# A change to a kernel

A Trainium2 kernel in raw Bass. Each change is traced through the code before it is run; then its result is given, and at the end why.

## The inputs

From the reference program:

~~~python
D_MODEL = 1024
BATCH = 1
SEQ = 256
DEPTH = 2
EPS = 1e-6
RET_HEADS = 4
RET_DK = 128
RET_DV = 128
RET_CHUNK = 128
ROPE_BASE = 10000.0
DA_PATTERNS = ((128, 1), (512, 4), (2048, 16))
DA_HEADS_PER_GROUP = 4
DA_HEADS = DA_HEADS_PER_GROUP * len(DA_PATTERNS)
DA_DH = 64
ML_HEADS = 4
ML_DK = 64
ML_DV = 128
ML_CHUNK = 128
ML_CONV = 4
D_FF = 2816
N_EXPERTS = 8
TOP_K = 2
D_FF_EXPERT = 3584
SPLIT_SIZES = (RET_HEADS * RET_DK, RET_HEADS * RET_DK, RET_HEADS * RET_DV, RET_HEADS * RET_DV,
               DA_HEADS * DA_DH, DA_HEADS * DA_DH, DA_HEADS * DA_DH,
               ML_HEADS * ML_DK, ML_HEADS * ML_DK, ML_HEADS * ML_DV, ML_HEADS * ML_DV, ML_HEADS, ML_HEADS,
               D_MODEL, D_MODEL, D_MODEL)
P_IN = sum(SPLIT_SIZES)
kernel_name = 'hybrid_gated_retention_dilattn_mlstm_moe'
_drawn_inputs = setup_inputs
def setup_inputs(seed: int = 0) -> dict:
    key = jax.random.key(seed)
    ks = jax.random.split(key, 24)
    f32 = jnp.float32
    def nrm(k, shape, scale):
        return jax.random.normal(k, shape, f32) * scale
    n_dense = (DEPTH + 1) // 2
    n_moe = DEPTH // 2
    ret_w = RET_HEADS * RET_DV
    da_out = DA_HEADS_PER_GROUP * DA_DH
    ml_w = ML_HEADS * ML_DV
    return {
        'x': nrm(ks[0], (BATCH, SEQ, D_MODEL), 1.0),
        'norm1_w': 1.0 + nrm(ks[1], (DEPTH, D_MODEL), 0.05),
        'w_in': nrm(ks[2], (DEPTH, D_MODEL, P_IN), D_MODEL ** -0.5),
        'ret_norm_w': 1.0 + nrm(ks[3], (DEPTH, ret_w), 0.05),
        'da_q_norm_w': 1.0 + nrm(ks[4], (DEPTH, DA_DH), 0.05),
        'da_k_norm_w': 1.0 + nrm(ks[5], (DEPTH, DA_DH), 0.05),
        'ml_conv_w': nrm(ks[6], (DEPTH, ML_CONV, 2 * ML_HEADS * ML_DK), ML_CONV ** -0.5),
        'ml_i_bias': nrm(ks[7], (DEPTH, ML_HEADS), 0.1),
        'ml_f_bias': jnp.linspace(3.0, 6.0, ML_HEADS, dtype=f32)[None, :] + nrm(ks[8], (DEPTH, ML_HEADS), 0.1),
        'ml_norm_w': 1.0 + nrm(ks[9], (DEPTH, ml_w), 0.05),
        'w_br_ret': nrm(ks[10], (DEPTH, ret_w, D_MODEL), ret_w ** -0.5),
        'w_br_da': nrm(ks[11], (DEPTH, da_out, D_MODEL), da_out ** -0.5),
        'w_br_ml': nrm(ks[12], (DEPTH, ml_w, D_MODEL), ml_w ** -0.5),
        'w_out': nrm(ks[13], (DEPTH, D_MODEL, D_MODEL), D_MODEL ** -0.5),
        'norm2_w': 1.0 + nrm(ks[14], (DEPTH, D_MODEL), 0.05),
        'ffn_w_gate': nrm(ks[15], (n_dense, D_MODEL, D_FF), D_MODEL ** -0.5),
        'ffn_w_up': nrm(ks[16], (n_dense, D_MODEL, D_FF), D_MODEL ** -0.5),
        'ffn_w_down': nrm(ks[17], (n_dense, D_FF, D_MODEL), D_FF ** -0.5),
        'moe_w_router': nrm(ks[18], (n_moe, D_MODEL, N_EXPERTS), D_MODEL ** -0.5),
        'moe_b_router': nrm(ks[19], (n_moe, N_EXPERTS), 0.01),
        'moe_w_gate': nrm(ks[20], (n_moe, N_EXPERTS, D_MODEL, D_FF_EXPERT), D_MODEL ** -0.5),
        'moe_w_up': nrm(ks[21], (n_moe, N_EXPERTS, D_MODEL, D_FF_EXPERT), D_MODEL ** -0.5),
        'moe_w_down': nrm(ks[22], (n_moe, N_EXPERTS, D_FF_EXPERT, D_MODEL), D_FF_EXPERT ** -0.5),
    }
def setup_inputs(seed=0):
    import zlib
    import numpy as np
    out = dict(_drawn_inputs(seed))
    spreads = {}
    factors = {'da_q_norm_w': 7.983, 'da_k_norm_w': 4.295, 'ml_i_bias': 64.0, 'moe_b_router': 3.716}
    for name, (base, spread) in spreads.items():
        noise = np.random.default_rng([zlib.crc32(name.encode()), seed]).standard_normal(out[name].shape)
        drawn = base * np.exp(spread * noise) if base else spread * noise
        out[name] = __import__('jax').numpy.asarray(drawn.astype(out[name].dtype))
    for name, factor in factors.items():
        out[name] = (out[name] * factor).astype(out[name].dtype)
    return out
~~~

## The kernel

This version passes the check below. Parts that the changes do not touch are left out, as marked.

~~~python
from contextlib import ExitStack
import math
import numpy as np
import concourse.bass as bass
from concourse import mybir
F32 = mybir.dt.float32
F32R = mybir.dt.float32r
I32 = mybir.dt.int32
ALU = mybir.AluOpType
ACT = mybir.ActivationFunctionType
AX = mybir.AxisListType.X
P = 128
D = 1024
KD = D // P
S = 256
TT = S // P
DEPTH = 2
# ... lines 18 to 21 left out
GH, DH = 4, 64
NH = NG * GH
MH, MDK, MDV = 4, 64, 128
TAPS = 4
FF = 2816
NE, FE = 8, 3584
C = 512
# ... lines 29 to 34 stand in the diff
IN_GATES = IN_MV + 2 * MH * MDV
IN_G = IN_GATES + 2 * MH
# ... lines 37 to 42 left out
Z_G = Z_MO + MH * MDV
ZW = Z_G + 3 * D
RING_A, RING_B, RING_L = 2, 6, 3
ROUND = 6
N_LOOP = 8
N_G = 6
A_SLOTS = 2 + 2 * N_LOOP + 6 + 2 * N_G + 2 + 1 + 2 + 4
F_CHUNKS = FF // C
F_SLOTS = 6 * (F_CHUNKS + 1)
# ... lines 52 to 58 left out
ITEMS = NE + EXTRA
# ... lines 60 to 65 left out
    at = 0
# ... lines 67 to 75 left out
def build(nc, a):
    with ExitStack() as ctx:
# ... lines 78 to 81 left out
        def over(place, name, shape, dt, at=0):
            return nc.alloc_sbuf_tensor_at("sb_" + name, shape, dt, offset=home[place] + at)
        def sem(name):
            return ctx.enter_context(nc.semaphore(name))
# ... lines 86 to 92 left out
        hhi = sb("hhi", [P, KD, S], F32R)
        hlo = sb("hlo", [P, KD, S], F32R)
        ahi = sb("ahi", [P, 4, S], F32R)
        alo = sb("alo", [P, 4, S], F32R)
        w1 = sb("w1", [P, TT * D])
        w2 = sb("w2", [P, GH * BLK])
        w4a = sb("w4a", [P, 4, S + TAPS - 1])
        w4b = sb("w4b", [P, 4, S])
        rows = sb("rows", [MH, 3, S])
        st = sb("st", [P, 448])
        root = sb("root", [P, 128])
        eid = sb("eid", [1, 16], I32)
        ps = ctx.enter_context(nc.psum_tensor("ps", [P, 8, 512], F32))
# ... lines 106 to 112 left out
        def par(name, at, n=1):
            return small[:, SMALL[name][0] + at:SMALL[name][0] + at + n]
        zf = z[:, :, :].rearrange("p t n -> p (t n)")
        ident, tri, ones, iota = con("ident"), con("tri"), con("ones"), con("iota")
# ... lines 117 to 119 left out
        mlmask = con("mlmask")
# ... lines 121 to 127 stand in the diff
        mss, mrs, mden = stat(52, 8), stat(60, 8), stat(68, 8)
        dss = stat(76, 48).rearrange("p (t n) -> p t n", t=TT)
        drs = stat(124, 48).rearrange("p (t n) -> p t n", t=TT)
# ... lines 131 to 145 left out
        ssh = stat(436, 2 * TT).rearrange("p (h t) -> p h t", h=2)
        blk2 = w2[:, :].rearrange("p (h n) -> p h n", h=4)
# ... lines 148 to 154 stand in the diff
        rowt = w2[0:MH, :].rearrange("p (r s) -> p r s", s=S)
        ringb = zf[:, 0:RING_B * SLOT].rearrange("p (r n) -> p r n", r=RING_B)
        spare = zf[:, RING_B * SLOT:]
        y_sb = z[:, :, Z_G:Z_G + D]
        act_sb = spare[:, 0:TT * C].rearrange("p (t n) -> p t n", t=TT)
        sil_sb = spare[:, TT * C:2 * TT * C].rearrange("p (t n) -> p t n", t=TT)
        at = 2 * TT * C
# ... lines 162 to 167 stand in the diff
        split = sem("split")
        narrow_hi, narrow_lo = sem("narrow_hi"), sem("narrow_lo")
        total_in, mean_ok, root_ok, half_ok = sem("total_in"), sem("mean_ok"), sem("root_ok"), sem("half_ok")
        used = sem("used")
        ident_in, consts_in, x_in, out_done = sem("ident_in"), sem("consts_in"), sem("x_in"), sem("out_done")
        dve_chain = sem("dve_chain")
        x_rest = sem("x_rest")
        x_half, y_half, tok_ok, table_in = sem("x_half"), sem("y_half"), sem("tok_ok"), sem("table_in")
        rstd_ok, diag_ok, rrow_mm = sem("rstd_ok"), sem("diag_ok"), sem("rrow_mm")
# ... lines 177 to 184 stand in the diff
        rot_step = sem("rot_step")
        rqk_t, rqk_sb, rsc_mm, rsc_sb, rpv_mm, rpv_sq, ro_out = (
            sem(n) for n in ("rqk_t", "rqk_sb", "rsc_mm", "rsc_sb", "rpv_mm", "rpv_sq", "ro_out"))
        dsq, dsum, dn_ok = sem("dsq"), sem("dsum"), sem("dn_ok")
        dqk_t, dqk_sb, dsc_mm, dsc_sb, dexp, dp_t, dp_sb, dpv_mm, dpv_sb = (
            sem(n) for n in ("dqk_t", "dqk_sb", "dsc_mm", "dsc_sb", "dexp", "dp_t", "dp_sb", "dpv_mm", "dpv_sb"))
        dln, dlse, dwt, do_out = sem("dln"), sem("dlse"), sem("dwt"), sem("do_out")
        msel_mm, mdw_in, mdw, msc_mm, msc_sb, mpv_mm, mh_sb, msq, mo_out = (
            sem(n) for n in ("msel_mm", "mdw_in", "mdw", "msc_mm", "msc_sb", "mpv_mm", "mh_sb", "msq", "mo_out"))
# ... lines 194 to 198 left out
        pick_ok, gather_mm, gt_hi, gt_lo, spread_t, spread_sb, scat_mm, y_hi, y_lo, gcol_ok = (
            sem(n) for n in ("pick_ok", "gather_mm", "gt_hi", "gt_lo", "spread_t", "spread_sb", "scat_mm", "y_hi",
                             "y_lo", "gcol_ok"))
        def number(layer, phase, s, r=0):
            at = layer * (A_SLOTS + F_SLOTS) + (A_SLOTS if phase == "B" else 0) + s
# ... lines 204 to 213 left out
        def wait_lo(eng, layer, phase, s, r=0):
            eng.wait_ge(split, number(layer, phase, s, r) + 1)
        def wait_split(eng, layer, phase, s, r=0):
# ... lines 217 to 221 left out
        def hi_of(act, layer, phase, s, r=0):
            size, sems, _ = ring(phase)
            o = ordinal(layer, phase, s)
            act.wait_ge(sems[o % size], (r * (ROUND // size) + (o // size + 1)) * 16)
            if number(layer, phase, s) >= RING_L:
                act.wait_ge(used, number(layer, phase, s, r) + 1 - RING_L)
            n = width(layer, phase, s)
            nc.scalar.activation(whi[:, lane(layer, phase, s), 0:n], raw_slot(layer, phase, s)[:, 0:n],
                                 ACT.Copy).then_inc(hi_done, 1)
        def lo_of(dve, layer, phase, s, r=0):
# ... lines 232 to 255 left out
        def wait_used(eng, layer, phase, s, r=0):
            eng.wait_ge(used, number(layer, phase, s, r) + 1)
        Q_HALF, Q_MV, Q_MO, Q_G = N_LOOP, N_LOOP + 1, N_LOOP + 2, N_LOOP + 3
        N_Q = Q_G + N_G
        S_BR = 2 + 2 * N_Q
# ... lines 261 to 277 left out
        def _(sp):
# ... lines 279 to 362 left out
            sp.dma_start(a["out"].rearrange("b (t p) d -> p (b t) d", p=P), x[:, :, :]).then_inc(out_done, 16)
# ... lines 364 to 373 stand in the diff
                v, e = root[:, 0:width], root[:, 64:64 + width]
# ... lines 375 to 378 left out
                pool.tensor_scalar(v, total, 1.0 / n, EPS, ALU.mult, ALU.add).then_inc(mean_ok, 1)
                pool.wait_ge(mean_ok, roots[0])
                pool.tensor_tensor(out, v, e, ALU.pow).then_inc(done, 1)
            pool.memset(root[:, 64:128], -0.5).then_inc(half_ok, 1)
            pool.wait_ge(half_ok, 1)
            pool.wait_ge(ident_in, 32)
            for layer in range(DEPTH):
# ... lines 386 to 403 stand in the diff
                nc.tensor.matmul(out, lh, rh, start=start, stop=False)
                nc.tensor.matmul(out, ll, rh, start=False, stop=False)
                return nc.tensor.matmul(out, lh, rl, start=False, stop=stop)
            def mm(out, l, r, start=True, stop=True):
                return nc.tensor.matmul(out, l, r, start=start, stop=stop)
# ... lines 409 to 426 stand in the diff
                        for t in range(TT):
# ... lines 428 to 439 stand in the diff
                    wait_lo(pe, layer, "A", s)
                    hi, lo = (w[:, lane(layer, "A", s), :].rearrange("p (k n) -> p k n", n=C) for w in (whi, wlo))
                    for c in range(4):
                        for kk in range(KH):
                            m = mm3(ps[:, c, 0:S], hi[:, kk, c * P:(c + 1) * P], lo[:, kk, c * P:(c + 1) * P],
# ... lines 445 to 457 stand in the diff
                    for t in range(TT):
# ... lines 459 to 464 stand in the diff
                        elif q == 1:
                            pe.wait_ge(conv_pad, L)
                        elif q <= Q_G + 1:
                            pe.wait_ge(z_out, r * 3 + (layer * Q_G + q - 1))
                        else:
                            pe.wait_ge(g_out, layer * N_G + q - 1 - Q_G)
# ... lines 471 to 480 left out
                if layer == 0:
# ... lines 482 to 494 stand in the diff
                    for q in (2, 3, 4):
                        z_chunk(q, 0, i)
# ... lines 497 to 511 stand in the diff
                    m.then_inc(rqk_t, 1)
# ... lines 513 to 607 left out
                for q in range(Q_HALF, N_Q):
                    for h in range(2):
# ... lines 610 to 617 stand in the diff
                branch(0, 2, (ahi, alo))
# ... lines 619 to 624 left out
                wait_lo(pe, layer, "A", S_BR + 2)
# ... lines 626 to 634 left out
                    m.then_inc(used if half else br_half, 1)
# ... lines 636 to 656 stand in the diff
                if layer == 0:
# ... lines 658 to 668 stand in the diff
                            pe.wait_ge(d_out, (F_CHUNKS - 1 if n < 4 else i) * 4)
# ... lines 670 to 673 left out
                    def f_down(s, i, r=0, k=4):
# ... lines 675 to 682 stand in the diff
                        hi, lo = (w[:, ln, 0:k * C].rearrange("p (k n) -> p k n", k=k) for w in (whi, wlo))
                        for kk in range(k):
                            m = mm3(ps[:, 6 - 2 * h + t, :], lhs[0][:, rows0 + kk, t * P:(t + 1) * P],
# ... lines 686 to 696 stand in the diff
                    f_up(6, 1)
# ... lines 698 to 722 left out
                    for t in range(TT):
                        m = f_last(s + 7, t, 1, (hhi, hlo), KD - kl, kl, False)
                    m.then_inc(used, 1)
# ... lines 726 to 748 stand in the diff
                            k = KH * h + kk
# ... lines 750 to 758 stand in the diff
                def e_turn(n):
# ... lines 760 to 775 left out
                def gather(n):
                    pe.wait_ge(pick_ok, n + 1)
                    for k in range(KD):
# ... lines 779 to 785 stand in the diff
                    for k, bank in enumerate((5, 6, 7, 2)):
                        half = slice(k % 2 * C, (k % 2 + 1) * C)
# ... lines 788 to 790 left out
                def turn_picks():
                    for t in range(TT):
                        mm(ps[:, 7, S:S + 1], pick[:, t, :], gsel[:, t:t + 1], start=t == 0, stop=t == 1)
                    for t in range(TT):
                        m = turn(ps[:, 7, t * P:(t + 1) * P], pick[:, t, :])
# ... lines 796 to 803 stand in the diff
                    pe.wait_ge(d_out, j * E_SUMS + F_SUMS)
# ... lines 805 to 829 left out
                last = pe.value_load(eid[0:1, 14:15], min_val=NE - 1, max_val=ITEMS - 1)
# ... lines 831 to 834 left out
        def _(act):
            def turned_hi(n, done, dcount, scale, banks):
                for b in banks:
                    act.wait_ge(done, dcount + b + 1)
# ... lines 839 to 846 stand in the diff
            act.wait_ge(ident_in, 32)
            for layer in range(DEPTH):
# ... lines 849 to 859 left out
                nc.scalar.activation(w4b[:, :, :], w4b[:, :, :], ACT.Silu).then_inc(conv_act, 1)
# ... lines 861 to 873 stand in the diff
                def da_squares():
                    act.wait_ge(z_out, layer * Q_G + Z_DV // C)
# ... lines 876 to 878 left out
                def col_exp_():
                    act.wait_ge(col_sb, L)
# ... lines 881 to 995 left out
                if layer == 0:
                    def f_silu(s, i, r=0, n=C):
# ... lines 998 to 1000 left out
                        for t in range(TT):
                            nc.scalar.activation(sil_sb[:, t, 0:n], ps[:, t, 0:n], ACT.Silu,
                                                 scale=rstd2[:, t:t + 1]).then_inc(silu, 1)
                    def f_hi(i, dst, n=4):
                        for t in range(TT):
                            act.wait_ge(a_t, i * 2 + t + 1)
# ... lines 1007 to 1014 stand in the diff
                        f_silu(s + 1, i, r, n)
# ... lines 1016 to 1023 stand in the diff
                    hi_of(act, 0, "B", F_SLOTS - 2)
                    f_hi(F_CHUNKS, hhi[:, KD - HALF // P:, :], n=HALF // P)
# ... lines 1026 to 1030 left out
                act.wait_ge(rstd_ok, 2 * DEPTH)
                nc.scalar.activation(w1t[:, 1, :], x[:, 1, :], ACT.Copy, scale=rstd2[:, 1:2]).then_inc(tok_ok, 1)
# ... lines 1033 to 1040 stand in the diff
                            m.then_inc(gt_hi, 1)
                def e_silu(s, n, r):
                    wait_used(act, 1, "B", s, r)
                    act.wait_ge(a_ok, n + F_TILES)
                    nc.scalar.activation(sil_sb[:, 0, :], ps[:, 0, :], ACT.Silu).then_inc(silu, 1)
                def e_hi(n, at=0):
                    act.wait_ge(a_t, n + (F_TILES + 1))
                    nc.scalar.activation(ahi[:, :, at:at + CAP], ps[:, 2, :].rearrange("p (k c) -> p k c", k=4),
                                         ACT.Copy).then_inc(a_hi, 1)
                def y_out(s, r, n):
                    wait_used(act, 1, "B", s, r)
                    act.wait_ge(gcol_ok, n + 1)
                    nc.scalar.activation(yhi[:, :], ps[:, 3:5, :].rearrange("p h n -> p (h n)"), ACT.Copy,
                                         scale=gcol).then_inc(y_hi, 1)
# ... lines 1055 to 1104 left out
        def _(dve):
            V = nc.vector
            chained = [0]
            def link(ins):
                chained[0] += 1
                ins.then_inc(dve_chain, 1)
                dve.wait_ge(dve_chain, chained[0])
# ... lines 1112 to 1121 left out
            def total():
                V.tensor_tensor(ss2, ssh[:, 0, :], ssh[:, 1, :], ALU.add).then_inc(total_in, 1)
            def minus_hi(out, src, scale, hi):
                if scale is None:
                    return V.tensor_tensor(out, src, hi.bitcast(F32), ALU.subtract)
                return V.scalar_tensor_tensor(out=out, in0=src, scalar=scale, in1=hi.bitcast(F32),
                                              op0=ALU.mult, op1=ALU.subtract)
            def turned_lo(n, scale, banks):
                for b in banks:
# ... lines 1131 to 1138 stand in the diff
            link(V.memset(w4a[:, :, :], 0.0))
            dve.wait_ge(ident_in, 32)
            for layer in range(DEPTH):
                L = layer + 1
                def lo_a(s, r=0):
                    lo_of(dve, layer, "A", s, r)
# ... lines 1145 to 1169 left out
                for j in range(TAPS):
                    for c in range(4):
# ... lines 1172 to 1174 left out
                        else:
                            m = V.scalar_tensor_tensor(out=w4b[:, c, :], in0=w4a[:, c, j:j + S], scalar=tap,
                                                       in1=w4b[:, c, :], op0=ALU.mult, op1=ALU.add)
                    if j < TAPS - 1:
# ... lines 1179 to 1187 stand in the diff
                    for t in range(TT):
                        dst = z[:, t, c:c + n] if isinstance(r, int) else z[:, t, bass.ds(r * (3 * C) + c, n)]
                        m = V.tensor_scalar(dst, ps[:, pair(q) + t, 0:n], rstd2[:, t:t + 1], None, ALU.mult)
                    m.then_inc(z_out, 1)
                lo_a(5)
# ... lines 1193 to 1224 stand in the diff
                    A, B, Cc = (w2[:, n * 512:(n + 1) * 512].rearrange("p (h d) -> p h d", d=64) for n in range(3))
                    V.tensor_tensor(A, x1, cos, ALU.mult)
                    V.tensor_tensor(Cc, x1, sin, ALU.mult)
                    step(1, V.tensor_tensor(B, x2, sin, ALU.mult))
# ... lines 1229 to 1253 stand in the diff
                z_copy(Q_HALF)
# ... lines 1255 to 1440 left out
                    def f_round(s, i, r=0, before=True):
                        lo_(s, r)
                        f_mult(s - 3 if before else s - 1, i - 1, r)
                        lo_(s + 1, r)
                        if before:
                            f_sum(s - 2, 0, r)
                        lo_(s + 2, r)
                        if before:
                            f_sum(s - 1, 1, r)
                        lo_(s + 3, r)
                        f_lo(i - 1, ahi, alo)
                        lo_(s + 4, r)
                        lo_(s + 5, r)
# ... lines 1454 to 1544 left out
                def e_lo(n, at=0):
                    dve.wait_ge(a_hi, n + (F_TILES + 1))
                    minus_hi(alo[:, :, at:at + CAP], ps[:, 2, :].rearrange("p (k c) -> p k c", k=4), None,
                             ahi[:, :, at:at + CAP]).then_inc(a_lo, 1)
                def e_lo_tokens(j):
                    for k in range(KD):
                        if k % 4 == 0:
# ... lines 1552 to 1558 stand in the diff
                def scattered(n):
                    for k, bank in enumerate((5, 6, 7, 2)):
                        dve.wait_ge(scat_mm, n * 4 + k + 1)
                        v = x[:, k // 2, k % 2 * C:(k % 2 + 1) * C]
                        V.tensor_tensor(v, v, ps[:, bank, :], ALU.add).then_inc(d_out, 1)
# ... lines 1564 to 1569 left out
                def item(j):
# ... lines 1571 to 1622 left out
    half = RDV // 2
# ... lines 1624 to 1674 left out
~~~

## The check

Each version is built for the chip and then run in the instruction-level simulator with its race detector on. The run must end, and the outputs must be finite and agree with the reference within bounds. A version can fail by a data race, a semaphore race, a deadlock, NaN or inf, wrong values, a read of memory that it has not written, or a refusal by the build. The simulator fills memory that was never written with NaN and refuses most reads of bytes that still belong to an earlier tile.

## Change 1, to the kernel above

~~~diff
--- before.py
+++ after.py
@@ -29,6 +29,7 @@
 SLOT = 4 * C
 KH = KD // 2
 BLK = 3 * P
+GW = 32 + MH
 IN_DV_END = 2048 + 3 * NH * DH
 IN_QK = IN_DV_END
 IN_MV = IN_QK + 2 * MH * MDK
@@ -121,7 +122,6 @@
         def stat(at, n):
             return st[:, at:at + n]
         ss2, rstd2 = stat(0, 2), stat(2, 2)
-        z8 = stat(4, 16).rearrange("p (t n) -> p t n", t=TT)
         ccol = stat(20, 8).rearrange("p (t h) -> p t h", t=TT)
         emcol = stat(28, 8)
         rss, rrs = stat(36, 8), stat(44, 8)
@@ -148,7 +148,7 @@
         blkz = z[:, :, 0:2 * BLK].rearrange("p t (h n) -> p t h n", h=2)
         blkm = z[:, :, 2 * BLK:4 * BLK].rearrange("p t (h n) -> p t h n", h=2)
         qk = w1[:, :].rearrange("p (c s) -> p c s", s=S)
-        diag, rrow = w2[:, 0:TT * P].rearrange("p (t n) -> p t n", t=TT), w2[:, S:2 * S]
+        diag, rrow = w2[:, 0:TT * P].rearrange("p (t n) -> p t n", t=TT), w2[:, 5 * S:6 * S]
         w1t = w1[:, :].rearrange("p (t n) -> p t n", t=TT)
         big1 = w1[:, 0:TT * 512].rearrange("p (t n) -> p t n", t=TT)
         big2 = w1[:, TT * 512:].rearrange("p (t n) -> p t n", t=TT)
@@ -162,6 +162,8 @@
         pick = spare[:, at:at + TT * CAP].rearrange("p (t n) -> p t n", t=TT)
         gsel, gcol = spare[:, at + TT * CAP:at + TT * CAP + TT], spare[:, at + TT * CAP + TT:at + TT * CAP + TT + 1]
         nhi, nlo = (v[:, 0, 0:KD * NE] for v in (ahi, alo))
+        ghi, glo = (v[:, 0:2, :].rearrange("p a n -> p (a n)")[:, 0:KD * GW].rearrange("p (k g) -> p k g", g=GW)
+                    for v in (ahi, alo))
         raw_a = [sem(f"raw_a{i}") for i in range(RING_A)]
         raw_b = [sem(f"raw_b{i}") for i in range(RING_B)]
         hi_done = sem("hi_done")
@@ -177,8 +179,8 @@
         ht_turned, ht_hi, ht_lo = sem("ht_turned"), sem("ht_hi"), sem("ht_lo")
         yt_turned = sem("yt_turned")
         conv_pad, conv_y, conv_act = (sem(n) for n in ("conv_pad", "conv_y", "conv_act"))
-        z8_mm, z8_sb, row_t, row_abs, row_exp, row_ln, rows_ok = (
-            sem(n) for n in ("z8_mm", "z8_sb", "row_t", "row_abs", "row_exp", "row_ln", "rows_ok"))
+        z8_mm, row_abs, row_exp, row_ln, rows_ok = (
+            sem(n) for n in ("z8_mm", "row_abs", "row_exp", "row_ln", "rows_ok"))
         col_t, col_sb, col_exp = sem("col_t"), sem("col_sb"), sem("col_exp")
         z_out, g_out = sem("z_out"), sem("g_out")
         rg_act, mo_act = sem("rg_act"), sem("mo_act")
@@ -364,10 +366,25 @@
             sp.wait_ge(out_done, 16)
         @block.gpsimd
         def _(pool):
-            def split_narrow(n, src):
+            def split_narrow(src):
                 pool.tensor_copy(nhi, src).then_inc(narrow_hi, 1)
-                pool.wait_ge(narrow_hi, n + 1)
+                pool.wait_ge(narrow_hi, DEPTH + 1)
                 pool.tensor_tensor(nlo, src, nhi.bitcast(F32), ALU.subtract).then_inc(narrow_lo, 1)
+            def split_gates(layer):
+                src = par("gates", layer * KD * 8, KD * 8).rearrange("p (k g) -> p k g", g=8)
+                if layer == 0:
+                    for v in (ghi, glo):
+                        pool.tensor_scalar(v[:, :, MH:32], ident[:, 0:32 - MH].unsqueeze(1).to_broadcast(
+                            [P, KD, 32 - MH]), 0.0, None, ALU.mult)
+                at = (slice(0, MH), slice(32, GW))
+                for g in range(2):
+                    m = pool.tensor_copy(ghi[:, :, at[g]], src[:, :, g * MH:(g + 1) * MH])
+                m.then_inc(narrow_hi, 1)
+                pool.wait_ge(narrow_hi, layer + 1)
+                for g in range(2):
+                    m = pool.tensor_tensor(glo[:, :, at[g]], src[:, :, g * MH:(g + 1) * MH],
+                                           ghi[:, :, at[g]].bitcast(F32), ALU.subtract)
+                m.then_inc(narrow_lo, 1)
             roots = [0]
             def inverse_root(out, total, n, done):
                 width = math.prod(out.shape[1:])
@@ -386,18 +403,20 @@
                 inverse_root(rstd2, ss2, D, rstd_ok)
                 if layer > 0:
                     wait_used(pool, 0, "B", F_SLOTS - 1)
-                split_narrow(layer, par("gates", layer * KD * 8, KD * 8))
+                split_gates(layer)
                 inverse_root(drs, dss, DH, root_ok)
                 inverse_root(rrs, rss, RDV, root_ok)
                 inverse_root(mrs, mss, MDV, root_ok)
                 if layer == DEPTH - 1:
                     wait_used(pool, layer, "A", S_BR + 1)
-                    split_narrow(DEPTH, par("router", 0, KD * NE))
+                    split_narrow(par("router", 0, KD * NE))
                 inverse_root(rstd2, ss2, D, rstd_ok)
         def pair(q):
             return 4 - 2 * (q % 3) if q < N_LOOP else 2 * (q % 2)
         def turn_bank(n, b):
             return 6 + b % 2 if n % 3 == 0 else 4 + b
+        def row(n, k):
+            return k if n % 3 == 0 else (k + KH) % KD
         @block.tensor
         def _(pe):
             def mm3(out, lh, ll, rh, rl, start, stop):
@@ -409,18 +428,25 @@
             def turn(out, src):
                 n = src.shape[0]
                 return nc.tensor.transpose(out, src, ident[0:n, 0:n])
-            def product(layer, phase, s, r, banks, lhs, rows0, first, last, n=C, k=KH):
+            def product(layer, phase, s, r, banks, lhs, rows0, first, last, n=C, k=KH, mid=None, ready=None):
                 wait_lo(pe, layer, phase, s, r)
                 ln = lane(layer, phase, s)
                 hi = whi[:, ln, 0:k * n].rearrange("p (k n) -> p k n", k=k)
                 lo = wlo[:, ln, 0:k * n].rearrange("p (k n) -> p k n", k=k)
                 lh, ll = lhs
                 for t, b in enumerate(banks):
+                    if mid and t == 1:
+                        mid()
                     for kk in range(k):
+                        if ready is not None and t == 0 and kk % 2 == 0:
+                            pe.wait_ge(ht_lo, ready + kk // 2 + 1)
                         m = mm3(ps[:, b, 0:n], lh[:, rows0 + kk, t * P:(t + 1) * P],
                                       ll[:, rows0 + kk, t * P:(t + 1) * P], hi[:, kk, :], lo[:, kk, :],
                                       first and kk == 0, last and kk == k - 1)
                 m.then_inc(used, 1)
+            def warm(n):
+                for _ in range(n):
+                    mm(ps[:, 0, 0:P], ident, ident)
             def turn_tokens(src, n, done, banks):
                 for b in banks:
                     for kk in range(2):
@@ -428,12 +454,16 @@
                             m = turn(ps[:, turn_bank(n, b), kk * S + t * P:kk * S + (t + 1) * P],
                                      src[:, t, (2 * b + kk) * P:(2 * b + kk + 1) * P])
                     m.then_inc(done, 1)
+            pe.wait_ge(half_ok, 1)
+            for _ in range(16):
+                mm(ps[0:64, 0, 0:64], root[:, 64:128], root[:, 64:128])
             pe.wait_ge(ident_in, 32)
             for layer in range(DEPTH):
                 L = layer + 1
                 if layer == 0:
                     pe.wait_ge(x_in, 16)
                     turn_tokens(x, 0, ht_turned, (0, 1))
+                    warm(16)
                 def conv_chunk(h):
                     s = 2 * h
                     pe.wait_ge(ht_lo, 4 * (3 * layer) + 2 * h + 2)
@@ -445,13 +475,11 @@
                                     hhi[:, KH * h + kk, :], hlo[:, KH * h + kk, :],
                                     h == 0 and kk == 0, h == 1 and kk == KH - 1)
                     m.then_inc(used, 1)
-                def gate_columns():
+                def gate_rows():
                     pe.wait_ge(narrow_lo, layer + 1)
-                    for t in range(TT):
-                        for k in range(KD):
-                            m = mm3(ps[:, 6, t * 8:t * 8 + 8], hhi[:, k, t * P:(t + 1) * P],
-                                    hlo[:, k, t * P:(t + 1) * P], nhi[:, k * 8:k * 8 + 8], nlo[:, k * 8:k * 8 + 8],
-                                    k == 0, k == KD - 1)
+                    for k in range(KD):
+                        m = mm3(ps[0:GW, 6, 0:S], ghi[:, k, :], glo[:, k, :], hhi[:, k, :], hlo[:, k, :],
+                                k == 0, k == KD - 1)
                     m.then_inc(z8_mm, 1)
                 def root_row():
                     pe.wait_ge(diag_ok, L)
@@ -459,6 +487,8 @@
                         m = mm(ps[:, 7, t * P:(t + 1) * P], ones, diag[:, t, :])
                     m.then_inc(rrow_mm, 1)
                 def z_chunk(q, h, r=0):
+                    if q == Q_MV and h == 0:
+                        pe.wait_ge(col_sb, L)
                     if h == 0:
                         if q == 0:
                             pe.wait_ge(ht_lo, 4 * (3 * layer) + 2)
@@ -482,13 +512,7 @@
                     pe.wait_ge(consts_in, 16)
                 root_row()
                 z_chunk(0, 1)
-                gate_columns()
-                pe.wait_ge(conv_pad, L)
-                pe.wait_ge(z8_sb, L)
-                for g in range(2):
-                    for t in range(TT):
-                        m = turn(ps[0:MH, 7, g * S + t * P:g * S + (t + 1) * P], z8[:, t, g * MH:(g + 1) * MH])
-                m.then_inc(row_t, 1)
+                gate_rows()
                 z_chunk(1, 0)
                 z_chunk(1, 1)
                 with pe.Fori(0, (N_LOOP - 2) // 3) as i:
@@ -497,15 +521,14 @@
                         z_chunk(q, 1, i)
                 def ml_columns():
                     pe.wait_ge(rows_ok, L)
+                    pe.wait_ge(z_out, layer * Q_G + N_LOOP)
                     for g, row in enumerate((0, 2)):
                         for t in range(TT):
-                            m = turn(ps[:, 7, g * 8 + t * 4:g * 8 + t * 4 + 4], rows[:, row, t * P:(t + 1) * P])
+                            m = turn(ps[:, 2, g * 8 + t * 4:g * 8 + t * 4 + 4], rows[:, row, t * P:(t + 1) * P])
                     m.then_inc(col_t, 1)
                 def ret_turn():
                     pe.wait_ge(rot_step, L * TT * ROT_STEPS)
                     for c in range(8):
-                        if c == 6:
-                            pe.wait_ge(col_sb, L)
                         for t in range(TT):
                             m = turn(ps[:, 4 + c // 2, c % 2 * S + t * P:c % 2 * S + (t + 1) * P],
                                      z[:, t, c * P:(c + 1) * P])
@@ -610,8 +633,11 @@
                         z_chunk(q, h)
                         for step in behind.get((q, h), ()):
                             step()
-                def branch(slot, bank, lhs):
-                    product(layer, "A", S_BR + slot, 0, (bank, bank + 1), lhs, 0, True, True)
+                def branch(slot, bank, lhs, mid=None):
+                    product(layer, "A", S_BR + slot, 0, (bank, bank + 1), lhs, 0, True, True, mid=mid)
+                def turn_y(half):
+                    pe.wait_ge(y_half, 2 * layer + half + 1)
+                    turn_tokens(y_sb, 3 * layer + 1, yt_turned, (2 * half, 2 * half + 1))
                 pe.wait_ge(do_out, L)
                 turn_out(2, 7, Z_DQ)
                 pe.wait_ge(g_out, L * N_G - 1)
@@ -636,21 +662,18 @@
                 pe.wait_ge(ot_lo, layer * 5 + 5)
                 for half in range(2):
                     pe.wait_ge(br_out, layer * 6 + 3 + half)
-                    branch(3 + half, 2 * (1 - half), (hhi, hlo))
+                    branch(3 + half, 2 * (1 - half), (hhi, hlo), mid=(lambda: turn_y(0)) if half else None)
                 for half in range(2):
                     for kh in range(2):
-                        if half == 0:
-                            pe.wait_ge(y_half, 2 * layer + kh + 1)
-                            turn_tokens(y_sb, 3 * layer + 1, yt_turned, (2 * kh, 2 * kh + 1))
-                            pe.wait_ge(ht_lo, 4 * (3 * layer + 1) + 2 * kh + 2)
                         if kh == 0:
                             pe.wait_ge(br_out, layer * 6 + 5 + half)
                         product(layer, "A", S_BR + 5 + 2 * half + kh, 0, (2 * (1 - half), 2 * (1 - half) + 1),
-                                (hhi, hlo), KH * kh, kh == 0, kh == 1)
+                                (hhi, hlo), row(1, KH * kh), kh == 0, kh == 1,
+                                mid=(lambda: turn_y(1)) if half == 0 and kh == 0 else None,
+                                ready=4 * (3 * layer + 1) + 2 * kh if half == 0 else None)
                         if half == 1 and kh == 0:
                             pe.wait_ge(x_half, 2 * layer + 1)
                             turn_tokens(x, 3 * layer + 2, ht_turned, (0, 1))
-                pe.wait_ge(ht_lo, 4 * (3 * layer + 2) + 2)
                 def turn_rest():
                     pe.wait_ge(x_half, 2 * layer + 2)
                     turn_tokens(x, 3 * layer + 2, ht_turned, (2, 3))
@@ -658,11 +681,11 @@
                     def f_gate(s, i, r=0, n=C):
                         pe.wait_ge(silu, i * 2)
                         for h in range(2):
-                            product(0, "B", s + h, r, (0, 1), (hhi, hlo), KH * h, h == 0, h == 1, n)
+                            product(0, "B", s + h, r, (0, 1), (hhi, hlo), row(2, KH * h), h == 0, h == 1, n)
                     def f_up(s, i, r=0, n=C):
                         pe.wait_ge(a_ok, i * 2)
                         for h in range(2):
-                            product(0, "B", s + h, r, (2, 3), (hhi, hlo), KH * h, h == 0, h == 1, n)
+                            product(0, "B", s + h, r, (2, 3), (hhi, hlo), row(2, KH * h), h == 0, h == 1, n)
                     def f_turn(i, n=4, first=False):
                         pe.wait_ge(a_ok, i * 2 + 2)
                         if not first:
@@ -675,8 +698,9 @@
                         pe.wait_ge(a_lo, i * 2 + 2)
                         for h in range(2):
                             product(0, "B", s + h, r, (6 - 2 * h, 7 - 2 * h), (ahi, alo), 0, True, True, k=k)
-                    def f_first(s, bank, h, first):
-                        product(0, "B", s, 0, (bank, bank + 1), (hhi, hlo), KH * h, first, not first)
+                    def f_first(s, bank, h, first, ready=None):
+                        product(0, "B", s, 0, (bank, bank + 1), (hhi, hlo), row(2, KH * h), first, not first,
+                                ready=ready)
                     def f_last(s, t, h, lhs, rows0, k, first):
                         wait_lo(pe, 0, "B", s)
                         ln = lane(0, "B", s)
@@ -686,11 +710,10 @@
                                     lhs[1][:, rows0 + kk, t * P:(t + 1) * P], hi[:, kk, :], lo[:, kk, :],
                                     first and kk == 0, not first and kk == k - 1)
                         return m
-                    f_first(0, 2, 0, True)
+                    f_first(0, 2, 0, True, ready=8)
                     turn_rest()
                     f_first(1, 0, 0, True)
-                    pe.wait_ge(ht_lo, 4 * 3)
-                    f_first(2, 0, 1, False)
+                    f_first(2, 0, 1, False, ready=10)
                     f_first(3, 2, 1, False)
                     f_gate(4, 1)
                     f_turn(0, first=True)
@@ -726,23 +749,32 @@
                     continue
                 pe.wait_ge(narrow_lo, DEPTH + 1)
                 for h in range(2):
-                    if h == 1:
+                    if h == 0:
+                        pe.wait_ge(ht_lo, 4 * (3 * layer + 2) + 2)
+                    else:
                         turn_rest()
-                        pe.wait_ge(ht_lo, 4 * (3 * layer + 3))
-                    for t in range(TT):
-                        for k in range(KH * h, KH * h + KH):
-                            m = mm3(ps[:, 2 + t, 0:NE], hhi[:, k, t * P:(t + 1) * P],
-                                    hlo[:, k, t * P:(t + 1) * P], nhi[:, k * NE:(k + 1) * NE],
+                        warm(6)
+                    for k in range(KH * h, KH * h + KH):
+                        if h == 1 and k % 2 == 0:
+                            pe.wait_ge(ht_lo, 4 * (3 * layer + 2) + k // 2 + 1)
+                        for t in range(TT):
+                            kr = row(2, k)
+                            m = mm3(ps[:, 2 + t, 0:NE], hhi[:, kr, t * P:(t + 1) * P],
+                                    hlo[:, kr, t * P:(t + 1) * P], nhi[:, k * NE:(k + 1) * NE],
                                     nlo[:, k * NE:(k + 1) * NE], k == 0, k == KD - 1)
                 m.then_inc(lg_mm, 1)
+                warm(11)
                 pe.wait_ge(sel_ok, 1)
                 mm(ps[:, 1, 0:NE], tri, rt[:, 0, :])
                 mm(ps[:, 1, NE:2 * NE], tri, rt[:, 1, :], stop=False)
                 mm(ps[:, 1, NE:2 * NE], ones, rt[:, 0, :], start=False)
                 mm(ps[:, 1, 2 * NE:3 * NE], ones, rt[:, 0, :], stop=False)
                 mm(ps[:, 1, 2 * NE:3 * NE], ones, rt[:, 1, :], start=False).then_inc(cnt_mm, 1)
-                def e_product(s, r, bank):
+                warm(5)
+                def e_product(s, r, bank, item=None):
                     for h in range(2):
+                        if item is not None:
+                            pe.wait_ge(gt_lo, item * 2 + h + 1)
                         wait_lo(pe, 1, "B", s + h, r)
                         hi, lo = (w.rearrange("p (k n) -> p k n", k=KH) for w in e_lane(s + h))
                         for kk in range(KH):
@@ -750,9 +782,9 @@
                             m = mm3(ps[:, bank, :], hhi[:, k, 0:CAP], hlo[:, k, 0:CAP], hi[:, kk, :], lo[:, kk, :],
                                     k == 0, k == KD - 1)
                         m.then_inc(used, 1)
-                def e_gate(s, n, r):
+                def e_gate(s, n, r, item=None):
                     pe.wait_ge(silu, n + F_TILES)
-                    e_product(s, r, 0)
+                    e_product(s, r, 0, item)
                 def e_up(s, n, r):
                     pe.wait_ge(a_ok, n + F_TILES)
                     e_product(s, r, 1)
@@ -779,7 +811,8 @@
                         for t in range(TT):
                             m = mm(ps[:, 5 + k // 4, k % 4 * P:(k % 4 + 1) * P], w1t[:, t, k * P:(k + 1) * P],
                                    pick[:, t, :], start=t == 0, stop=t == 1)
-                    m.then_inc(gather_mm, 1)
+                        if k % KH == KH - 1:
+                            m.then_inc(gather_mm, 1)
                 def scatter(n):
                     pe.wait_ge(y_lo, n + 1)
                     pe.wait_ge(spread_sb, n + 1)
@@ -796,8 +829,7 @@
                     m.then_inc(spread_t, 1)
                 def item(j):
                     n0 = j * E_CHUNKS
-                    pe.wait_ge(gt_lo, j + 1)
-                    e_gate(0, n0, n0)
+                    e_gate(0, n0, n0, j)
                     if not isinstance(j, int):
                         scatter(j - 1)
                     e_up(2, n0, n0)
@@ -839,8 +871,8 @@
                     for kk in range(2):
                         k = 2 * b + kk
                         src = ps[:, turn_bank(n, b), kk * S:(kk + 1) * S]
-                        m = nc.scalar.activation(hhi[:, k, :], src, ACT.Copy, scale=scale(k)) if scale else \
-                            nc.scalar.activation(hhi[:, k, :], src, ACT.Copy)
+                        m = nc.scalar.activation(hhi[:, row(n, k), :], src, ACT.Copy, scale=scale(k)) if scale else \
+                            nc.scalar.activation(hhi[:, row(n, k), :], src, ACT.Copy)
                     m.then_inc(ht_hi, 1)
             act.wait_ge(half_ok, 1)
             nc.scalar.activation(root[:, 0:1], root[:, 64:65], ACT.Copy).then_inc(table_in, 1)
@@ -861,13 +893,13 @@
                 hi_of(act, layer, "A", 5)
                 if layer == 0:
                     act.wait_ge(consts_in, 16)
+                hi_of(act, layer, "A", 6)
                 act.wait_ge(row_abs, L)
                 nc.scalar.activation(rowt[:, 2, :], rowt[:, 3, :], ACT.Exp, scale=-1.0).then_inc(row_exp, 1)
                 act.wait_ge(row_exp, L)
                 nc.scalar.activation(rowt[:, 3, :], rowt[:, 2, :], ACT.Ln, bias=ones[0:MH, 0:1]).then_inc(row_ln, 1)
-                with act.Fori(0, (N_LOOP - 2) // 3) as i:
-                    for s in range(6, 6 + ROUND):
-                        hi_of(act, layer, "A", s, i)
+                for s in range(7, 2 + 2 * N_LOOP):
+                    hi_of(act, layer, "A", s)
                 def silu_rg():
                     act.wait_ge(z_out, layer * Q_G + Z_DQ // C)
                     nc.scalar.activation(z[:, :, Z_RG:Z_DQ], z[:, :, Z_RG:Z_DQ], ACT.Silu).then_inc(rg_act, 1)
@@ -1007,8 +1039,8 @@
                             nc.scalar.activation(dst[:, :, t * P:(t + 1) * P],
                                                  ps[:, 4 + t, 0:n * P].rearrange("p (k c) -> p k c", k=n),
                                                  ACT.Copy).then_inc(a_hi, 1)
-                    def f_round(s, i, r=0, n=C):
-                        for k in range(4):
+                    def f_round(s, i, r=0, n=C, ahead=0):
+                        for k in range(ahead, 4):
                             hi_of(act, 0, "B", s + k, r)
                         f_hi(i - 1, ahi)
                         hi_of(act, 0, "B", s + 4, r)
@@ -1016,8 +1048,10 @@
                         hi_of(act, 0, "B", s + 5, r)
                     hi_of(act, 0, "B", 3)
                     act.wait_ge(rstd_ok, 2)
+                    nc.scalar.activation(root[:, 127:128], root[:, 64:65], ACT.Silu).then_inc(table_in, 1)
+                    hi_of(act, 0, "B", 4)
                     f_silu(2, 0)
-                    f_round(4, 1)
+                    f_round(4, 1, ahead=1)
                     with act.Fori(0, F_CHUNKS - 2) as i:
                         f_round(10, i + 2, i)
                     f_round(F_SLOTS - 8, F_CHUNKS, n=HALF)
@@ -1033,8 +1067,9 @@
                 act.wait_ge(lg_d, 1)
                 nc.scalar.activation(v12[:, :, 2:3], v12[:, :, 2:3], ACT.Exp).then_inc(lg_e, 1)
                 def gathered_hi(n):
-                    act.wait_ge(gather_mm, n + 1)
                     for k in range(KD):
+                        if k % KH == 0:
+                            act.wait_ge(gather_mm, n * 2 + k // KH + 1)
                         m = nc.scalar.activation(hhi[:, k, 0:CAP], ps[:, 5 + k // 4, k % 4 * P:(k % 4 + 1) * P], ACT.Copy,
                                                  scale=par("norm2", KD + k))
                         if k % 4 == 3:
@@ -1131,8 +1166,8 @@
                     dve.wait_ge(ht_hi, 4 * n + b + 1)
                     for kk in range(2):
                         k = 2 * b + kk
-                        m = minus_hi(hlo[:, k, :], ps[:, turn_bank(n, b), kk * S:(kk + 1) * S], scale and scale(k),
-                                     hhi[:, k, :])
+                        m = minus_hi(hlo[:, row(n, k), :], ps[:, turn_bank(n, b), kk * S:(kk + 1) * S],
+                                     scale and scale(k), hhi[:, row(n, k), :])
                     m.then_inc(ht_lo, 1)
             def wide(v, n):
                 return v.unsqueeze(len(v.shape)).to_broadcast(list(v.shape) + [n])
@@ -1179,9 +1214,13 @@
                         link(m)
                 m.then_inc(conv_y, 1)
                 dve.wait_ge(z8_mm, L)
-                for t in range(TT):
-                    m = V.tensor_scalar(z8[:, t, :], ps[:, 6, t * 8:t * 8 + 8], rstd2[:, t:t + 1], None, ALU.mult)
-                m.then_inc(z8_sb, 1)
+                R = lambda n: rowt[:, n, :]
+                V.tensor_tensor(R(0), ps[0:MH, 6, 0:S], rrow[0:MH], ALU.mult)
+                link(V.tensor_tensor(R(1), ps[32:GW, 6, 0:S], rrow[32:GW], ALU.mult))
+                V.tensor_scalar(R(0), R(0), par("ib", layer)[0:MH], None, ALU.add)
+                link(V.tensor_scalar(R(1), R(1), par("fb", layer)[0:MH], None, ALU.add))
+                V.scalar_tensor_tensor(out=R(3), in0=R(1), scalar=-1.0, in1=R(1), op0=ALU.mult,
+                                       op1=ALU.max).then_inc(row_abs, 1)
                 def z_copy(q, r=0):
                     wait_used(dve, layer, "A", 3 + 2 * q, r)
                     _, c, n = chunk(q)
@@ -1193,32 +1232,30 @@
                 z_copy(0)
                 if layer == 0:
                     dve.wait_ge(consts_in, 16)
-                dve.wait_ge(row_t, L)
-                R = lambda n: rowt[:, n, :]
-                V.tensor_scalar(R(0), ps[0:MH, 7, 0:S], par("ib", layer)[0:MH], None, ALU.add)
-                link(V.tensor_scalar(R(1), ps[0:MH, 7, S:2 * S], par("fb", layer)[0:MH], None, ALU.add))
-                V.scalar_tensor_tensor(out=R(3), in0=R(1), scalar=-1.0, in1=R(1), op0=ALU.mult, op1=ALU.max).then_inc(row_abs, 1)
-                dve.wait_ge(row_exp, L)
-                link(V.tensor_scalar(R(4), R(2), 1.0, None, ALU.add))
-                link(V.tensor_scalar(R(5), R(4), 1.0, None, ALU.subtract))
-                link(V.tensor_tensor(R(5), R(2), R(5), ALU.subtract))
-                link(V.reciprocal(R(4), R(4)))
-                link(V.tensor_tensor(R(5), R(5), R(4), ALU.mult))
-                dve.wait_ge(row_ln, L)
-                link(V.tensor_tensor(R(3), R(3), R(5), ALU.add))
-                V.scalar_tensor_tensor(out=R(1), in0=R(1), scalar=0.0, in1=R(3), op0=ALU.min, op1=ALU.subtract)
-                link(V.memset(R(5), 1.0))
-                link(V.tensor_tensor_scan(R(4), R(5), R(1), 0.0, ALU.mult, ALU.add))
-                link(V.tensor_tensor(rows[:, 0, :], R(0), R(4), ALU.subtract))
-                link(V.tensor_tensor_scan(R(2), rows[:, 0, :], rows[:, 0, :], 0.0, ALU.max, ALU.max))
-                V.tensor_scalar(rows[:, 1, :], R(2), -1.0, None, ALU.mult)
-                V.scalar_tensor_tensor(out=rows[:, 2, :], in0=R(4), scalar=-1.0, in1=R(2), op0=ALU.mult,
-                                       op1=ALU.subtract).then_inc(rows_ok, 1)
+                def rows_forget():
+                    dve.wait_ge(row_exp, L)
+                    link(V.tensor_scalar(R(4), R(2), 1.0, None, ALU.add))
+                    link(V.tensor_scalar(R(5), R(4), 1.0, None, ALU.subtract))
+                    link(V.tensor_tensor(R(5), R(2), R(5), ALU.subtract))
+                    link(V.reciprocal(R(4), R(4)))
+                    link(V.tensor_tensor(R(5), R(5), R(4), ALU.mult))
+                    dve.wait_ge(row_ln, L)
+                    link(V.tensor_tensor(R(3), R(3), R(5), ALU.add))
+                    V.scalar_tensor_tensor(out=R(1), in0=R(1), scalar=0.0, in1=R(3), op0=ALU.min, op1=ALU.subtract)
+                def rows_scan():
+                    link(V.memset(R(5), 1.0))
+                    link(V.tensor_tensor_scan(R(4), R(5), R(1), 0.0, ALU.mult, ALU.add))
+                    link(V.tensor_tensor(rows[:, 0, :], R(0), R(4), ALU.subtract))
+                    link(V.tensor_tensor_scan(R(2), rows[:, 0, :], rows[:, 0, :], 0.0, ALU.max, ALU.max))
+                    V.tensor_scalar(rows[:, 1, :], R(2), -1.0, None, ALU.mult)
+                    V.scalar_tensor_tensor(out=rows[:, 2, :], in0=R(4), scalar=-1.0, in1=R(2), op0=ALU.mult,
+                                           op1=ALU.subtract).then_inc(rows_ok, 1)
                 def rotate(t):
                     def step(n, ins):
                         ins.then_inc(rot_step, 1)
                         dve.wait_ge(rot_step, t * ROT_STEPS + (layer * TT * ROT_STEPS + n))
-                    dve.wait_ge(z_out, t * 3 + (layer * Q_G + 2))
+                    dve.wait_ge(z_out, layer * Q_G + 2)
+                    dve.wait_ge(rows_ok, L)
                     v = z[:, bass.ds(t, 1), 0:Z_RV].rearrange("p t (h f d) -> p (t h) f d", f=2, d=64)
                     x1, x2 = v[:, :, 0, :], v[:, :, 1, :]
                     cos, sin = (rot[:, bass.ds(t, 1), f, :].to_broadcast([P, 8, 64]) for f in range(2))
@@ -1229,25 +1266,28 @@
                     step(2, V.tensor_tensor(x1, A, B, ALU.subtract))
                     step(3, V.tensor_tensor(A, x2, cos, ALU.mult))
                     step(4, V.tensor_tensor(x2, Cc, A, ALU.add))
-                with dve.Fori(0, (N_LOOP - 2) // 3) as i:
-                    for q in (2, 3, 4):
-                        for h in range(2):
-                            lo_a(2 + 2 * q + h, i)
-                        z_copy(q - 1, i)
-                        if q == 2:
-                            rotate(i)
+                for q in range(2, N_LOOP):
+                    lo_a(2 + 2 * q)
+                    lo_a(3 + 2 * q)
+                    z_copy(q - 1)
+                    if q == 2:
+                        rows_forget()
+                    elif q == 3:
+                        rows_scan()
+                    elif q < 6:
+                        rotate(q - 4)
                 for h in range(2):
                     lo_a(2 + 2 * Q_HALF + h)
                 z_copy(N_LOOP - 1)
-                lo_a(2 + 2 * Q_MV)
-                dve.wait_ge(col_t, L)
-                V.tensor_copy(st[:, 20:36], ps[:, 7, 0:16]).then_inc(col_sb, 1)
                 dve.wait_ge(dsq, L)
                 V.tensor_reduce(dss[:, 0, :], w2[:, :].rearrange("p (h d) -> p h d", d=DH), AX, ALU.add)
                 V.tensor_reduce(dss[:, 1, :], w1[:, 0:BLK * 4].rearrange("p (h d) -> p h d", d=DH), AX,
                                 ALU.add).then_inc(dsum, 1)
                 dve.wait_ge(dsum, L)
                 V.tensor_copy(dss[:, 0, 0:1], dss[:, 0, 0:1]).then_inc(total_in, 1)
+                dve.wait_ge(col_t, L)
+                V.tensor_copy(st[:, 20:36], ps[:, 2, 0:16]).then_inc(col_sb, 1)
+                lo_a(2 + 2 * Q_MV)
                 lo_a(3 + 2 * Q_MV)
                 dve.wait_ge(rsc_mm, L)
                 V.tensor_tensor(blk2, ps[:, 4:8, 0:BLK], decay, ALU.mult).then_inc(rsc_sb, 1)
@@ -1552,7 +1592,8 @@
                             dve.wait_ge(gt_hi, j * 2 + k // 4 + 1)
                         m = minus_hi(hlo[:, k, 0:CAP], ps[:, 5 + k // 4, k % 4 * P:(k % 4 + 1) * P],
                                      par("norm2", KD + k), hhi[:, k, 0:CAP])
-                    m.then_inc(gt_lo, 1)
+                        if k % 4 == 3:
+                            m.then_inc(gt_lo, 1)
                 def y_rest(n):
                     dve.wait_ge(y_hi, n + 1)
                     minus_hi(ylo[:, :], ps[:, 3:5, :].rearrange("p h n -> p (h n)"), gcol, yhi[:, :]).then_inc(y_lo, 1)
~~~

### Trace

1. Hunks in order.
- `GW = 36`; `z8`, `z8_sb` and `row_t` are removed.
- `rrow` moves from `w2[:, 256:512]` to `w2[:, 1280:1536]`.
- `ghi`/`glo` are new views: 288 words of `ahi`/`alo`, shape [P,8,36].
- Pool: `split_gates` is new (`narrow_hi`, `narrow_lo`); `split_narrow` serves only the router.
- `row(n,k)` rotates `hhi`/`hlo` rows by 4 for n%3≠0.
- PE: `product` gains `mid` and `ready`; `warm` and a 64×64 warm-up write bank 0.
- PE: `gate_rows` writes `ps[0:36,6,0:256]`; Q_MV waits `col_sb`; `ml_columns` moves to bank 2.
- PE: `turn_y` moves into `mid`; two `ht_lo` waits become `ready`; the router loop is reordered; `gather_mm` and `gt_lo` count two per item.
- ACT: slot 6 is hoisted, the loop unrolled, a dummy Silu added, `ahead=1`.
- DVE: gate rows from bank 6; `rows_forget`, `rows_scan`; loop unrolled; the `col_sb` copy moves.

2. Views. `w2` has 4·384=1536 columns, so `rrow` fits. `rowt` has 6 rows and R(5)=`w2[0:4,1280:1536]` aliases `rrow`. R(5) is first written in `rows_forget`, after `row_exp`, which follows `row_abs`, which follows `link` on the last `rrow` reader. Does R(1) still clash with `rrow`? The old place was R(1); the move removes that. `diag` aliases R(0), but `root_row` precedes `gate_rows` on PE, and the Trainium skill ("TensorE: Matmul & The Clock Gate") states that matmuls end in program order, so `z8_mm` covers it.

3. New DVE operands. `ps[32:GW,6]` times `rrow[32:GW]` into R(1) at partition 0: one PSUM input, one SBUF input, start 32, four partitions. Only one tensor input is in SBUF, so the two-quadrant hang condition is not met. The writer of `rrow` is in left-out lines.

4. `split_gates`, layer 0. Zero fill covers columns 4:32, copies 0:4 and 32:36; all 36 columns are written in both views. The fill carries no increment of its own. The reader is PE after `narrow_lo`, raised by the last `glo` subtract, several Pool instructions later on the same partitions. Counts: `narrow_hi` reaches 1, 2, then 3 for the router, matching `DEPTH + 1`; `narrow_lo` likewise.

5. `split_gates`, layer 1. The fill is under `if layer == 0`. Do columns 4:32 still hold zeros? `branch(0, 2, (ahi, alo))` and `f_hi(i - 1, ahi)` rewrite all of `ahi` in layer 0, and `f_lo` rewrites `alo`. So they hold finite activations. As stationary columns they produce output partitions 4:32 of bank 6 only, and DVE reads partitions 0:4 and 32:36. The garbage is finite and unread. The bytes belong to the same tensor, so no stale read arises. Overwrite order: `wait_used(pool, 0, "B", F_SLOTS - 1)` precedes it.

6. Bank 6 reuse. Turn n=0 uses banks 6/7. `gate_rows` follows `z_chunk(0, 1)` and `conv_chunk(1)`, whose wait is `ht_lo` ≥ 12·layer+4, so all four turned readers are done. `root_row` stays on bank 7. The removed `conv_pad` wait survives in `z_chunk` at q==1. Later bank 6 writers: `pair(q)` gives 4,2,0,4,2,0,4,2 for q=0..7, never 6; `ret_turn` waits `rot_step`, long after.

7. Warm-ups in bank 0. The first reads `root[:,64:128]` after `half_ok`; ACT also only reads there at that time. `warm(16)` precedes `conv_chunk(0)` with `start=True`. In layer 1, `warm(6)`, `warm(11)`, `warm(5)` write bank 0; the groups around them are in banks 2, 3 (router) and 1. Who last read bank 0? The w_out half=1 product uses banks 0,1, and its DVE sum raises `x_half`; `turn_rest` waits `x_half` ≥ 4 before `warm(6)`. Closed.

8. Dummy Silu writes `root[:,127:128]` from `root[:,64]`. Column 127 is −0.5, and Pool reads `e = root[:,64:64+width]`. Widths are 2, 48 and 8, so the furthest column read is 111. PE's warm-up read column 127; ACT's write follows waits on turned banks that PE raised later. The memset is ordered by `half_ok`. `table_in` gains one increment; no printed line waits for it, and the increment comes late in layer 0.

9. ACT/DVE/PE around the gates. ACT: `hi_of` 6 needs `used` ≥ 4 (slot 3, z_chunk(0,1)), then `row_abs`. DVE raises `row_abs` after `z8_mm`, which needs `lo` of slot 3 and `narrow_lo`, both earlier. DVE q=2: `lo_a(6)`, `lo_a(7)`; slot 7 hi follows Ln and needs `used` ≥ 5 (slot 4, lo done before). No cycle. Unrolled slots 6..17 equal the old 6..11 with r=0,1, since r adds ROUND=6.

10. `rotate`. t=0 at q=4, t=1 at q=5, as before two calls. `z_out` ≥ 2 covers columns 0:Z_RV for both t. A, B, Cc overlay `rowt`; `rows_ok` orders them after `rows_scan`, whose chain follows `row_ln`. In `rows_forget`, the unlinked write of R(1) is followed by the linked memset, as the old sequence had it, and one DVE op intervenes before the scan reads R(1).

11. Bank 2 for `ml_columns`. q=7 uses banks 2,3; `z_out` ≥ 11·layer+8 means `z_copy(7)` finished. q=8 uses bank 0; Q_MV=9 uses `pair(9)`=2 and waits `col_sb`. Deadlock question: DVE raises `col_sb` after `dsq` and `col_t`. `ml_columns` guarded `ret_turn` at c==6 and must stand before z_chunk(9,0); its place in `behind` is left out. `dsq` comes from `da_squares`, needing `z_out` ≥ Z_DV//C ≤ 8; its order against `hi_of` is left out. DVE's `lo_a(20)` now follows `col_sb`, and PE needs it only after that wait. Bank 7 no longer holds columns, so dropping the c==6 wait is safe.

12. Row rotation. `turn_y(0)` runs inside branch 4, which reads `hhi` rows 0..3; ACT writes row(1,0..3)=4..7, so no overlap. Product kh=0 reads rows 4..7 with `ready`+1,+2. `turn_y(1)` writes rows 0..3 after branch 4 completes in PE order; kh=1 reads row(1,4)=0 with ready+3,+4 in total. Turn n=2 (0,1) follows half=1 kh=0, which read rows 4..7, and writes 4..7 while kh=1 reads 0..3. Previously which rows did it write? Rows 0..3 under the unrotated order, consistent. `turn_rest` writes 0..3 after kh=1. Banks 4..7 for turns against `br_out` waits: `y_half` 1 implies half-0 sums done; other users of banks 4,5 are left out.

13. FFN and router waits. n=2: `ready=8` gives 9,10; `ready=10` gives 11,12. Router layer 1: base 20; h=0 waits 22; k=4 waits 23, k=6 waits 24. `f_last` uses `hhi` rows `KD - kl`.. with `f_hi` to the same rows, unrotated on both sides. Router groups lie in separate banks 2, 3.

14. Gather. `gather_mm` 2n+1 after bank 5, 2n+2 after bank 6; ACT reads bank 5 while PE writes 6. `gt_lo` 2j+h+1 covers rows 4h..4h+3 of both hi and lo. DVE reads bank 5 after `gt_hi`, while ACT is on 6. `scatter(j-1)` follows `e_gate`, so after 2j+2. `hi_of` B4 hoisted before `f_silu` needs slot 1 used, independent of silu.

15. No printed line fails. The riskiest accesses are the layer-1 reuse of unzeroed `ghi` columns, closed because only partitions 0:4 and 32:36 are read, and bank 2, closed by the `z_out` and `col_sb` waits. The remaining risk lies in the left-out orderings of step 11 and in the unsignalled Pool fill. The version is expected to pass.

Verdict before the run: it passes the check (chance of passing: 66 in 100).

### Result

The version passed the check. It also gave the right result on a Trainium2 chip.

## Why change 1 passed

A near version failed with a data race:

~~~text
RaceCondition: Single-core race (core 0)
WRITE(sb_w2) without proper synchronization with prior op READ(sb_w2) which is DVE instruction #72, but this WRITE is only synchronized with DVE instructions through #70.
Prior Instruction I-6761 : DVE TensorScalarPtr out=[dt.float32@sb_rows_set+512:[[768, 4], [1, 256]]] in=[dt.float32@sb_w2_set+1024:[[1536, 4], [1, 256]], -1, dt.float32@sb_w2_set+512:[[1536, 4], [1, 256]]] op0=AluOpType.mult reverse0=False op1=AluOpType.subtract reverse1=False apply_transpose=False is_tensor_scalar_addr=False is_scalar_tensor_tensor=True is_tensor_tensor_scan=False negate_second_output=False  update:S[rows_ok]++1
[cut]
~~~

From that version to this one:

~~~diff
--- before.py
+++ after.py
@@ -1256,4 +1256,5 @@
                         dve.wait_ge(rot_step, t * ROT_STEPS + (layer * TT * ROT_STEPS + n))
                     dve.wait_ge(z_out, layer * Q_G + 2)
+                    dve.wait_ge(rows_ok, L)
                     v = z[:, bass.ds(t, 1), 0:Z_RV].rearrange("p t (h f d) -> p (t h) f d", f=2, d=64)
                     x1, x2 = v[:, :, 0, :], v[:, :, 1, :]
~~~

The tightest place is `w2`. In `rotate`, `A, B, Cc` are `w2[:, 0:512]`, `[512:1024]` and `[1024:1536]`, and they overlay `rowt`, whose rows are 256 columns each. The last instruction of `rows_scan` reads R(4) (column 1024) and R(2) (column 512) and raises `rows_ok`. The change unrolls the loop and calls `rows_scan()` at q=3 and `rotate(0)` at q=4, on the same engine.

The near version lacked `dve.wait_ge(rows_ok, L)`. Its message names that reader: inputs `sb_w2_set+1024` and `+512`, output `sb_rows_set+512`, `rows_ok++`. The writer is cut off; the wait that repairs it stands in `rotate`, whose first write over those columns is the `Cc` multiply, followed by `B`. The rule comes from the message: a write must be synchronized with an earlier read even on DVE, and coverage reached only #70 of the needed #72. The wait on `rows_ok` supplies it. In the earlier kernel the same reader ran before the loop, and `rotate` followed `z_out` ≥ 2 from `z_copy(1)`, issued after it; in the new order that count predates `rows_scan`.

The Trainium skill ("VectorE: DVE Perf Modes") measures stale same-engine read-after-write only. Harm on a chip from this write-after-read is not run.

The trace in hindsight. The forecast was right. Step 10 decided it: "`rows_ok` orders them after `rows_scan`" is the line the near version lacked. Step 15 still ranked the unzeroed `ghi` columns and bank 2 as riskier. Step 5 is false where it says that `branch(0, 2, (ahi, alo))` rewrites `ahi`: `product` only reads its `lhs`. The printed `f_hi(i - 1, ahi)` does write it in layer 0, so the conclusion stands. Step 10 counts one DVE op between the write of R(1) and the scan, but `lo_a(8)`, `lo_a(9)` and `z_copy(2)` of q=3 stand there as well. Step 1 counts two `ht_lo` waits turned into `ready`; the diff passes `ready` at three call sites, each in place of such a wait. Steps 3, 8, 11 and 12 rested on left-out lines, step 5 on the unprinted body of `f_lo`, and step 7 on assuming that the bank 0 sum raises `x_half`. The pass shows no deadlock over `col_sb` and `dsq`, no reported race on the unsignalled Pool fill, and correct values with stale `ghi` columns in layer 1, also on one chip run.

To carry over. When a change reorders DVE blocks whose scratch views overlay one SBUF tensor, find the last reader of the old view and check that the first writer of the new view waits on a count raised by that reader, by a later compute instruction of its engine, or by another engine after it had waited for one of these, or that an explicit drain stands between them. A wait that covered it in the old order may now be met earlier.
